# A change to a kernel

A Trainium2 kernel in Tile for eight cores. Each change is traced through the code before it is run; then its result is given, and at the end why.

## The inputs

From the reference program:

~~~python
D_MODEL = 1024
BATCH = 1
SEQ = 1024
DEPTH = 1
CHUNK = 64
Q_BLOCK = 128
SB_HEAD_DIM = 64
SB_HEADS = D_MODEL // 128
SB_WIDTH = SB_HEADS * SB_HEAD_DIM
SSM_WIDTH = D_MODEL // 2
SSM_GROUP = 16
SSM_GROUPS = SSM_WIDTH // SSM_GROUP
SSM_STATE = 64
N_MEM = 256
XA_HEADS = 4
XA_HEAD_DIM = D_MODEL // XA_HEADS
D_FF = 11 * D_MODEL // 4
CONV_WIDTH = 3
RMS_EPS = 1e-6
IN_WIDTH = 3 * SB_WIDTH + SSM_WIDTH + 2 * D_MODEL
kernel_name = "hybrid_stickbreak_s5_memxattn_convffn"
_drawn_inputs = setup_float32
def setup_float32(seed: int = 0) -> dict:
    key = jax.random.key(0)
    ks = jax.random.split(key, 32)
    L, D, G, P, C = DEPTH, D_MODEL, SSM_GROUPS, SSM_STATE, SSM_GROUP
    gain = lambda k: 1.0 + _normal(k, (L, D), 0.05)
    return {
        "x": _normal(ks[0], (BATCH, SEQ, D), 1.0),
        "mem": _normal(ks[1], (BATCH, N_MEM, D), 1.0),
        "norm_mix_pre": gain(ks[2]),
        "norm_mix_post": gain(ks[3]),
        "w_in": _normal(ks[4], (L, D, IN_WIDTH), D ** -0.5),
        "b_gate": _normal(ks[5], (L, 2 * D), 0.01),
        "ssm_a_re": -0.5 + _normal(ks[6], (L, G, P), 0.01),
        "ssm_a_im": jnp.pi * jnp.arange(P, dtype=jnp.float32)[None, None, :] + _normal(ks[7], (L, G, P), 0.01),
        "ssm_log_dt": jax.random.uniform(ks[8], (L, G), jnp.float32, math.log(1e-3), math.log(1e-1)),
        "ssm_b_re": _normal(ks[9], (L, G, P, C), (2 * C) ** -0.5),
        "ssm_b_im": _normal(ks[10], (L, G, P, C), (2 * C) ** -0.5),
        "ssm_c_re": _normal(ks[11], (L, G, C, P), (2 * P) ** -0.5),
        "ssm_c_im": _normal(ks[12], (L, G, C, P), (2 * P) ** -0.5),
        "ssm_d": _normal(ks[13], (L, SSM_WIDTH), 1.0),
        "ssm_w_glu": _normal(ks[14], (L, SSM_WIDTH, SSM_WIDTH), SSM_WIDTH ** -0.5),
        "ssm_b_glu": _normal(ks[15], (L, SSM_WIDTH), 0.01),
        "w_branch_attn": _normal(ks[16], (L, SB_WIDTH, D), SB_WIDTH ** -0.5),
        "w_branch_ssm": _normal(ks[17], (L, SSM_WIDTH, D), SSM_WIDTH ** -0.5),
        "w_out": _normal(ks[18], (L, D, D), D ** -0.5),
        "norm_xa_pre": gain(ks[19]),
        "norm_xa_post": gain(ks[20]),
        "norm_mem": gain(ks[21]),
        "xa_wq": _normal(ks[22], (L, D, D), D ** -0.5),
        "xa_wk": _normal(ks[23], (L, D, D), D ** -0.5),
        "xa_wv": _normal(ks[24], (L, D, D), D ** -0.5),
        "xa_wo": _normal(ks[25], (L, D, D), D ** -0.5),
        "norm_ffn_pre": gain(ks[26]),
        "norm_ffn_post": gain(ks[27]),
        "ffn_w_up": _normal(ks[28], (L, D, 2 * D_FF), D ** -0.5),
        "ffn_conv_w": _normal(ks[29], (L, CONV_WIDTH, 2 * D_FF), CONV_WIDTH ** -0.5),
        "ffn_conv_b": _normal(ks[30], (L, 2 * D_FF), 0.01),
        "ffn_w_down": _normal(ks[31], (L, D_FF, D), D_FF ** -0.5),
    }
def setup_float32(seed=0):
    import zlib
    import numpy as np
    out = dict(_drawn_inputs(seed))
    spreads = {}
    factors = {'b_gate': 8.0,
     'ssm_a_re': 64.0,
     'ssm_b_re': 3.708,
     'ssm_b_im': 3.676,
     'ssm_c_re': 3.647,
     'ssm_c_im': 3.682,
     'ssm_b_glu': 33.472,
     'ffn_conv_b': 7.978}
    for name, (base, spread) in spreads.items():
        noise = np.random.default_rng([zlib.crc32(name.encode()), seed]).standard_normal(out[name].shape)
        drawn = base * np.exp(spread * noise) if base else spread * noise
        out[name] = __import__('jax').numpy.asarray(drawn.astype(out[name].dtype))
    for name, factor in factors.items():
        out[name] = (out[name] * factor).astype(out[name].dtype)
    return out
def setup_inputs():
    return {k: jnp.asarray(v).astype(jnp.bfloat16) for k, v in setup_float32(0).items()}
~~~

## The kernel

This version passes the check below. Parts that the changes do not touch are left out, as marked.

~~~python
import numpy as np
import ml_dtypes
from concourse import mybir
import concourse.bass as bass
from concourse.libnrt import PhysicalAddress
from concourse.replica_groups import get_dma_mask_from_physical, logical_to_physical_core_id
AF = mybir.ActivationFunctionType
OP = mybir.AluOpType
BF = mybir.dt.bfloat16
F32 = mybir.dt.float32
AX = mybir.AxisListType
G8 = [list(range(8))]
EPS = 1e-6
MAGIC = 12582912.0
TWO_PI = 6.2831845
NT = 50 + 258
ARMS = 256
def input_shard_spec():
    a8 = ("core_a", "core_b", "hbm")
    ab = ("core_a", "core_b")
    return {
        "mem": (None, "hbm", None),
# ... lines 23 to 35 left out
    }
def _bf16_consts():
    ident = np.eye(128, dtype=np.float32)
    kk = np.arange(128)[:, None]
    cc = np.arange(128)[None, :]
    negtri = -(kk >= cc).astype(np.float32)
    negones = -np.ones((128, 128), np.float32)
    mask = np.where(kk >= cc, -30000.0, 0.0).astype(np.float32)
    return np.concatenate([ident, negtri, negones, mask], axis=1).astype(ml_dtypes.bfloat16)
def _f32_consts():
    top = (np.arange(128) < 64)[:, None]
    offs = [(0.0, -0.25), (0.25, 0.0), (0.5, 0.25), (0.25, 0.5), (0.5, 0.75), (0.75, 0.0)]
# ... lines 48 to 58 left out
def kernel(tc, ins, outs):
    nc = tc.nc
    V, A, PE, GP, SP = nc.vector, nc.scalar, nc.tensor, nc.gpsimd, nc.sync
    cb_d = nc.inline_tensor(_bf16_consts(), "cbf")
    cf_d = nc.inline_tensor(_f32_consts(), "cf32")
    nC = 50 + 50 + 129
    K = 1024
    zones = {"misc": [0, 25 * K], "w": [25 * K, 84 * K], "mn": [84 * K, 116 * K],
             "work": [116 * K, 207 * K + 800], "ffn": [116 * K, 207 * K], "xr": [84 * K, 100 * K], "late": [0, 0]}
    with tc.sbuf_pool(name="S", bufs=1) as S, tc.psum_pool(name="P", bufs=1) as P:
        def T(zone, name, shape, dt=BF, at=None):
            n = 1
            for s in shape[1:]:
                n *= s
            n *= 4 if dt == F32 else 2
            n = (n + 31) // 32 * 32
            if at is None:
                at = zones[zone][0]
                zones[zone][0] += n
                assert zones[zone][0] <= zones[zone][1], (zone, name, zones[zone])
            return S.tile(list(shape), dt, name=name, offset=at)
        def MM(name="mm", shape=(128, 512), dt=F32):
            return P.tile(list(shape), dt, name=name, tag="mm", bufs=4)
        def TP(name="tp"):
            return P.tile([128, 1024], BF, name=name, tag="tp", bufs=2)
        def ACC(name="acc"):
            return P.tile([128, 512], F32, name=name, tag="acc", bufs=2)
        def mm(out, l, r, s, e):
            PE.matmul(out, l, r, start=s, stop=e)
        def xchg(dst, src, rearrange=None, repeat=None, **kw):
            with tc.collective(replica_groups=G8, shared_outs=[dst[:]], sems=1) as cc:
                (r_,) = cc.sems
                if rearrange is not None:
                    n = cc.remote_dma_broadcast_einops(kw.pop("dview", dst[:]), src, remote_sem=r_, rearrange=rearrange, **kw)
                else:
                    n = cc.remote_dma_broadcast_einops(kw.pop("dview", dst[:]), src, remote_sem=r_, repeat=repeat)
                cc.wait_inc(r_, n, acquire=[dst[:]])
        cb = T("misc", "cb", [128, 512])
        ident, negtri, negones, maskm = [cb[:, i * 128:(i + 1) * 128] for i in range(4)]
# ... lines 98 to 102 left out
        negh = T("misc", "negh", [128, 8], F32)
        bhalf = T("misc", "bhalf", [128, 8], F32)
        ss = T("misc", "ss", [128, 48], F32)
        rs = T("misc", "rs", [128, 48], F32)
# ... lines 107 to 110 left out
        gB = [T("misc", f"gB{i}", [128, 1024]) for i in range(3)]
        gates = T("misc", "gates", [128, 8, 2, 128])
        yall = T("misc", "yall", [128, 4, 128])
        oall = T("misc", "oall", [128, 4, 128])
# ... lines 115 to 118 left out
        wglp = T("w", "wglp", [128, 4, 4, 128])
        wup0 = zones["w"][0]
        sp = T("w", "sp", [128, 4608])
        sps = T("w", "sps", [128, 3584])
        oT = T("w", "oT", [64, 1024])
        wdn = T("w", "wdn", [128, 3, 1024], at=wup0)
        wup = T("w", "wup", [128, 8, 704], at=wup0 + 6144)
        mn0 = zones["mn"][0]
        Mall = T("mn", "Mall", [128, 8, 8, 128], at=mn0)
        Nall = T("mn", "Nall", [128, 8, 1024], at=mn0 + 16 * K)
        xin = T("mn", "xin", [128, 8, 1024])
        junk = T("mn", "junk", [128, 1024])
        junk2 = T("mn", "junk2", [128, 1024])
        cf = T("mn", "cf", [128, nC])
        ph = T("mn", "ph", [128, 4, NT], F32)
        mag = T("mn", "mag", [128, 4, 50], F32)
        braw = T("mn", "braw", [128, 2, 4, 16])
        craw = T("mn", "craw", [64, 4, 64])
        rows_a = T("work", "rows_a", [16, 128])
        rows_c = T("work", "rows_c", [34, 128])
        rows_b = T("work", "rows_b", [4, 768])
        hT = T("work", "hT", [128, 8, 1024])
        wi = T("work", "wi", [128, 8, 4, 64])
        wg = T("work", "wg", [128, 8, 2, 128])
        dtl = T("work", "dtl", [128, 4])
        memt = T("mn", "memt", [128, 1024])
        zones["late"] = [zones["work"][0], zones["work"][0] + 16 * K]
        wq = T("work", "wq", [128, 8, 256])
        wk = T("work", "wk", [128, 8, 256])
        wv = T("work", "wv", [128, 8, 256])
        wo = T("work", "wo", [128, 2, 1024])
        kT = T("work", "kTv", [128, 4, 128])
        def rowsrc(ap):
            return ap.rearrange("(r c) -> r c", c=128)
        w_in = ins["w_in"][0].rearrange("(k p) n -> p k n", p=128)
# ... lines 154 to 156 left out
        A.dma_start(out=rows_a[8:12, :].rearrange("g (h p) -> g h p", h=2), in_=ins["ssm_a_re"][0].unsqueeze(1).to_broadcast([4, 2, 64]))
        A.dma_start(out=rows_a[12:16, :].rearrange("g (h p) -> g h p", h=2), in_=ins["ssm_a_im"][0].unsqueeze(1).to_broadcast([4, 2, 64]))
        A.dma_start(out=dtl[:], in_=ins["ssm_log_dt"][0:1, :].to_broadcast([128, 4]))
        A.dma_start(out=rows_a[0:8, :], in_=rowsrc(ins["norm_mix_pre"][0]))
        GP.dma_start(out=cb[:], in_=cb_d[:])
        GP.dma_start(out=cf[:], in_=cf_d[:])
        GP.memset(negh[:], -0.5)
        GP.memset(rows_b[:], 0.0)
        pid = SP.partition_id()
        for j in range(4):
            SP.dma_start(out=wi[:, :, j, :], in_=w_in[:, :, bass.ds(pid * 64 + 512 * j, 64)])
        SP.dma_start(out=braw[0:64, 0], in_=ins["ssm_b_re"][0].rearrange("g p c -> p g c"))
        SP.dma_start(out=braw[0:64, 1], in_=ins["ssm_b_im"][0].rearrange("g p c -> p g c"))
        SP.dma_start(out=craw[:, 0:2, :], in_=ins["ssm_c_re"][0].rearrange("g c p -> (g c) p").unsqueeze(1).to_broadcast([64, 2, 64]))
        SP.dma_start(out=craw[:, 2:4, :], in_=ins["ssm_c_im"][0].rearrange("g c p -> (g c) p").unsqueeze(1).to_broadcast([64, 2, 64]))
        SP.dma_start(out=rows_c[30:34, :].rearrange("g (s c) -> g s c", c=16), in_=ins["ssm_d"][0].rearrange("(g c) -> g c", c=16).unsqueeze(1).to_broadcast([4, 8, 16]))
        SP.dma_start(out=rows_c[0:8, :], in_=rowsrc(ins["norm_xa_pre"][0]))
        SP.dma_start(out=rows_c[8:16, :], in_=rowsrc(ins["norm_mem"][0]))
        SP.dma_start(out=rows_c[16:24, :], in_=rowsrc(ins["norm_ffn_pre"][0]))
        SP.dma_start(out=memt[:], in_=ins["mem"][0])
        for w_, nm in ((wk, "xa_wk"), (wv, "xa_wv"), (wq, "xa_wq")):
            SP.dma_start(out=w_[:], in_=ins[nm][0].rearrange("(k p) n -> p k n", p=128))
        SP.dma_start(out=wo[:], in_=ins["xa_wo"][0].rearrange("(k p) n -> p k n", p=128))
        SP.dma_start(out=rows_c[24:28, :].rearrange("k (r a) -> k r a", a=16), in_=ins["ssm_b_glu"][0].rearrange("(r k a) -> k r a", k=4, a=16))
        SP.dma_start(out=rows_c[28:30, :], in_=ins["b_gate"][0].rearrange("(s n) -> s n", s=2)[:, bass.ds(pid * 128, 128)])
        for s in range(2):
            SP.dma_start(out=wg[:, :, s, :], in_=w_in[:, :, bass.ds(pid * 128 + 2048 + 1024 * s, 128)])
        for (w_, nm) in ((wglu, "ssm_w_glu"), (wbs, "w_branch_ssm"), (wba, "w_branch_attn")):
# ... lines 185 to 189 left out
        SP.dma_start(out=wout[:], in_=ins["w_out"][0].rearrange("(k p) n -> p k n", p=128))
# ... lines 191 to 194 left out
        for gv in range(2):
            c0 = 2816 * gv
            SP.dma_start(out=rows_b[0:3, 384 * gv:384 * gv + 352], in_=cws[:, bass.ds(pid * 352 + c0, 352)])
            SP.dma_start(out=rows_b[3:4, 384 * gv:384 * gv + 352], in_=cbs[:, bass.ds(pid * 352 + c0, 352)])
        def rstd(dst, src, eps=EPS):
            V.tensor_scalar(src, src, 1.0 / 1024, eps, OP.mult, OP.add)
            GP.tensor_tensor(dst, src, negh[:, 0:1], OP.pow)
        with tc.manual_schedule(engines={mybir.EngineType.Activation}):
# ... lines 203 to 207 left out
            def xnorm(i):
                xi = xin[:, i, :]
                if i in (0, 2, 4, 5, 7):
                    A.activation(junk[:], xi, AF.Square, accum_out=ss[:, i:i + 1])
                else:
                    V.tensor_tensor_reduce(junk2[:], xi, xi, 1.0, 0.0, OP.mult, OP.add, ss[:, i:i + 1])
                rstd(rs[:, i:i + 1], ss[:, i:i + 1])
                V.tensor_scalar(xi, xi, rs[:, i:i + 1], None, OP.mult)
            def xtrans(g):
                for kp in range(4):
                    tp = TP()
                    tpv = tp[:].rearrange("p (b t) -> p b t", b=2)
                    for b in range(2):
                        for i in range(4):
                            PE.transpose(tpv[:, b, i * 128:(i + 1) * 128],
                                         xin[:, 4 * g + i, (2 * kp + b) * 128:(2 * kp + b + 1) * 128], ident)
                    for b in range(2):
                        k = 2 * kp + b
                        dst = hT[:, k, g * 512:(g + 1) * 512]
                        if b == 0:
                            A.activation(dst, tpv[:, b, :], AF.Copy, scale=g_mix[:, k:k + 1])
                        else:
                            V.tensor_scalar(dst, tpv[:, b, :], g_mix[:, k:k + 1], None, OP.mult)
            for i in range(8):
                xnorm(i)
            xtrans(0)
            dt, lr, fr, f8, r8, tm, den, wre, wim, t2, cre1, cim1 = [small[:, 4 * i:4 * i + 4] for i in range(12)]
# ... lines 235 to 264 left out
            QT = T("work", "QT", [128, 1024])
            KT = T("work", "KT", [128, 1024])
# ... lines 267 to 281 left out
            for c in range(2):
                for kb in range(4 * c + 3, -1, -1):
# ... lines 284 to 286 left out
                    order.append((c, kb))
            def zmm(ps, c, kb, w, stop):
                q0 = (c + 1) * 512 - w
                diag = kb >= 4 * c
                mm(ps[:, 0:w], KT[:, kb * 128:(kb + 1) * 128], QT[:, q0:q0 + w], True, stop and not diag)
                if diag:
                    mm(ps[:, 0:128], ident, maskm, False, stop)
# ... lines 294 to 364 left out
            V.tensor_scalar(cr[64:128], ct[64:128, 1], -1.0, None, OP.mult)
            def outer2(E, a_, b_, dst, ca, ia, cb_, ib):
                tav4 = a_[:].rearrange("p (g m c) -> p g m c", g=4, m=8)
                tbv4 = b_[:].rearrange("p (g m c) -> p g m c", g=4, m=8)
                for (tv, c__, ti) in ((tav4, ca, ia), (tbv4, cb_, ib)):
                    E.tensor_tensor(tv, c__.unsqueeze(2).to_broadcast([128, 4, 8, 16]),
                                    tx[:, :, 8 * ti:8 * ti + 8].unsqueeze(3).to_broadcast([128, 4, 8, 16]), OP.mult)
                E.tensor_tensor(dst, tav4, tbv4, OP.add)
# ... lines 373 to 427 left out
            V.tensor_tensor(ta[:], ysb[:], ysb[:], OP.mult)
            V.tensor_scalar(ta[:], ta[:], 4 * 0.044715, 1.0, OP.mult, OP.add)
            V.tensor_tensor(ta[:], ta[:], ysb[:], OP.mult)
            rstd(rs[:, 8:9], ss[:, 8:9])
            V.tensor_scalar(memt[:], memt[:], rs[:, 8:9], None, OP.mult)
            mT = T("xr", "mT", [128, 8, 128])
            tp = TP()
            for k in range(8):
                PE.transpose(tp[:, k * 128:(k + 1) * 128], memt[:, k * 128:(k + 1) * 128], ident)
            V.tensor_tensor(mT[:], tp[:].rearrange("p (k t) -> p k t", k=8), g_mem.unsqueeze(2).to_broadcast([128, 8, 128]), OP.mult)
            for kt in range(4):
                GP.tensor_copy(wglp[:, kt].rearrange("p k (r a) -> p k r a", a=16), wglu[:, kt, :].rearrange("p (r k a) -> p k r a", k=4, a=16))
            graw = T("xr", "graw", [128, 2, 1024])
            gsb = T("work", "gsb", [128, 8, 2, 128])
            for s in range(2):
                for g in range(2):
                    ps = MM("gps")
                    for k in range(8):
                        mm(ps[:], wg[:, k, s, :], hT[:, k, g * 512:(g + 1) * 512], k == 0, k == 7)
                    A.activation(graw[:, s, g * 512:(g + 1) * 512], ps[:], AF.Identity, scale=0.5, bias=bhalf[:, 4 + s:5 + s])
            wt = [T("xr", f"wt{i}", [128, 512]) for i in range(2)]
            yg = T("xr", "yg", [128, 8, 4, 16])
            yT = T("xr", "yT", [64, 1024])
            pat = dict(rearrange="R (k a) (S f) -> S R a k f", sizes=dict(a=16))
            oTv = oT[:].rearrange("p (r h i) -> p h r i", h=2, i=64)
            for c in range(2):
                oacc = ACC("oacc")
                for n_, kb in enumerate(range(0, 4 * c + 4)):
                    off_, w = spo[c, kb]
                    ps = MM("z2")
                    zmm(ps, c, kb, w, False)
                    last = (c, kb) not in sso
# ... lines 460 to 467 left out
                if c == 0:
                    for s in range(2):
                        A.activation(gsb[:, :, s, :].rearrange("p r (h i) -> p h r i", h=2),
                                     graw[:, s, :].rearrange("p (h r i) -> p h r i", h=2, i=64), AF.Tanh)
                    xchg(gates, gsb[:].rearrange("p r s i -> p (r s i)"), rearrange="R p (S f) -> S p R f",
                         dview=gates[:].rearrange("p r s i -> p r (s i)"))
                    A.activation(tb[:], ta[:], AF.Tanh, scale=2 * 0.7978845608028654)
                    for g in range(4):
                        gsl_ = slice(g * 128, (g + 1) * 128)
                        V.scalar_tensor_tensor(yg[:, :, g, :], tb[:, gsl_].rearrange("p (t c) -> p t c", t=8), 1.0,
                                               ysb[:, gsl_].rearrange("p (t c) -> p t c", t=8), OP.add, OP.mult)
                    tp = TP()
                    for q in range(4):
                        PE.transpose(tp[:, q * 128:(q + 1) * 128], yg[:, 2 * q:2 * q + 2].rearrange("p t g c -> p (t g c)"), ident)
                    yv = yT[:].rearrange("p (r h j q t) -> p h t q r j", h=2, j=8, q=4, t=2)
                    for t_ in range(2):
                        for h in range(2):
                            V.tensor_copy(yv[:, h, t_], tp[t_ * 64:t_ * 64 + 64, 0:512].rearrange("p (q h r j) -> p h q r j", q=4, h=2, j=8)[:, h])
                    xchg(yall, yT[:], dview=yall[:].rearrange_multi_partition("(r a) k f -> r a k f", a=16), **pat)
            xchg(oall, oT[:], dview=oall[:].rearrange_multi_partition("(r a) k f -> r a k f", a=16), **pat)
            ps = MM("kv")
            for i, w_ in enumerate((wk, wv)):
                for e in range(2):
                    o = ps[:, (2 * i + e) * 128:(2 * i + e + 1) * 128]
                    for k in range(8):
                        mm(o, w_[:, k, e * 128:(e + 1) * 128], mT[:, k, :], k == 0, k == 7)
            V.tensor_copy(kT[:].rearrange("p a b -> p (a b)"), ps[:])
            wqT = T("xr", "wqT", [128, 2, 8, 128])
            for e in range(2):
                tp = TP()
                for k in range(8):
                    PE.transpose(tp[:, k * 128:(k + 1) * 128], wq[:, k, e * 128:(e + 1) * 128], ident)
                V.tensor_copy(wqT[:, e].rearrange("p k d -> p (k d)"), tp[:])
            msl = T("work", "msl", [128, 8, 128])
            nsl = T("work", "nsl", [128, 1024])
            V.tensor_scalar(small[:, 52:60], g_xa, 1.0 / 16, None, OP.mult)
            for h in range(2):
                ps = MM("msl")
                for k4 in range(4):
                    k = 4 * h + k4
                    o = ps[:, k4 * 128:(k4 + 1) * 128]
                    mm(o, wqT[:, 0, k, :], kT[:, 0, :], True, False)
                    mm(o, wqT[:, 1, k, :], kT[:, 1, :], False, True)
                V.tensor_tensor(msl[:, 4 * h:4 * h + 4, :], ps[:].rearrange("p (k t) -> p k t", k=4),
                                small[:, 52 + 4 * h:56 + 4 * h].unsqueeze(2).to_broadcast([128, 4, 128]), OP.mult)
            for h in range(2):
                ps = MM("nsl")
                mm(ps[:], kT[:, 2, :], wo[:, 0, h * 512:(h + 1) * 512], True, False)
                mm(ps[:], kT[:, 3, :], wo[:, 1, h * 512:(h + 1) * 512], False, True)
                V.tensor_copy(nsl[:, h * 512:(h + 1) * 512], ps[:])
            mn_cc = tc.collective(replica_groups=G8, shared_outs=[Mall[:], Nall[:]], sems=2)
            cc_mn = mn_cc.__enter__()
            n_m = cc_mn.remote_dma_broadcast_einops(Mall[:].rearrange("p r k m -> p r (k m)"), msl[:].rearrange("p k m -> p (k m)"), remote_sem=cc_mn.sems[0], repeat="R p f -> S p R f")
            n_n = cc_mn.remote_dma_broadcast_einops(Nall[:], nsl[:], remote_sem=cc_mn.sems[1], repeat="R p f -> S p R f")
            for gv in range(2):
                SP.dma_start(out=wup[:, :, gv * 352:gv * 352 + 352],
                             in_=ins["ffn_w_up"][0].rearrange("(k p) n -> p k n", p=128)[:, :, bass.ds(pid * 352 + 2816 * gv, 352)])
            SP.dma_start(out=wdn[:, 0:2, :], in_=ins["ffn_w_down"][0, 0:256].rearrange("(k p) n -> p k n", p=128))
            SP.dma_start(out=wdn[0:96, 2, :], in_=ins["ffn_w_down"][0, 256:352])
            tp = TP()
            for b in range(6):
                PE.transpose(tp[:, 4 * b:4 * b + 4], rows_b[:, b * 128:(b + 1) * 128], ident[0:4, 0:4])
# ... lines 530 to 532 left out
            yh = T(fz, "yh", [128, 4, 128])
            osm = T(fz, "osm", [128, 4, 128])
            mgs = T(fz, "mgs", [128, 8, 128])
            mga = T(fz, "mga", [128, 8, 128])
            V.tensor_scalar(yh[:], yall[:], 0.5, None, OP.mult)
            ps = MM("glu")
            for b in range(4):
                for kt in range(4):
                    mm(ps[:, b * 128:(b + 1) * 128], wglp[:, kt, b, :], yall[:, kt, :], kt == 0, kt == 3)
            for b in range(4):
                A.activation(th[:, b, :], ps[:, b * 128:(b + 1) * 128], AF.Tanh, scale=0.5, bias=bhalf[:, b:b + 1])
            V.scalar_tensor_tensor(osm[:].rearrange("p a b -> p (a b)"), th[:].rearrange("p a b -> p (a b)"), 1.0,
                                   yh[:].rearrange("p a b -> p (a b)"), OP.add, OP.mult)
            for (w_, src, dst, s) in ((wbs, osm, mgs, 1), (wba, oall, mga, 0)):
                for h in range(2):
                    ps = MM("br")
                    for b in range(4):
                        for kt in range(4):
# ... lines 551 to 557 left out
            gf = [T(fz, f"gf{i}", [128, 512]) for i in range(2)]
            def half(t, h):
                return t[:, h * 512:(h + 1) * 512]
            def tree(s4, t2, rows, n, eps, dst):
                if n == 4:
                    V.tensor_tensor(t2[rows, 0:1], s4[rows, 0:1], s4[rows, 1:2], OP.add)
                    V.tensor_scalar(t2[rows, 1:2], s4[rows, 2:3], t2[rows, 0:1], eps, OP.add, OP.add)
                else:
                    V.tensor_scalar(t2[rows, 1:2], s4[rows, 0:1], eps, None, OP.add)
                V.tensor_tensor(s4[rows, n - 1:n], s4[rows, n - 1:n], t2[rows, 1:2], OP.add)
                GP.tensor_tensor(dst, s4[rows, n - 1:n], negh[rows, 0:1], OP.pow)
            def post(accp, res, gb, dst, si, rows=slice(0, 128), eps=EPS):
                s4, t2 = ss[:, si:si + 4], ss[:, si + 4:si + 6]
                for q in range(4):
                    h, o = divmod(q, 2)
                    A.activation(jk[h][rows, o * 256:o * 256 + 256], accp[q][rows, 0:256], AF.Square, scale=1.0 / 32, accum_out=s4[rows, q:q + 1])
                    V.tensor_tensor(gf[h][rows, o * 256:o * 256 + 256], accp[q][rows, 0:256], gb[rows, q * 256:(q + 1) * 256], OP.mult)
                r_ = rs[rows, si:si + 1]
                tree(s4, t2, rows, 4, eps, r_)
                for h in range(2):
                    V.scalar_tensor_tensor(dst[rows, h * 512:(h + 1) * 512], gf[h][rows, :], r_, res[rows, h * 512:(h + 1) * 512], OP.mult, OP.add)
            ALL = slice(0, 128)
            def presq(xn, si):
                s4, t2 = ss[:, si:si + 4], ss[:, si + 4:si + 6]
                for h in range(2):
                    A.activation(jk[h][:], half(xn, h), AF.Square, scale=1.0 / 32, accum_out=s4[:, h:h + 1])
                tree(s4, t2, ALL, 2, EPS, rs[:, si:si + 1])
                return rs[:, si:si + 1]
            macc = [MM("macc") for q in range(4)]
            for q in range(4):
                for k in range(8):
                    mm(macc[q][:, 0:256], mga[:, k, :], wout[:, k, q * 256:(q + 1) * 256], k == 0, k == 7)
            post(macc, xown, gB[0], x1, 10, eps=4 * EPS)
            h2T = T(fz, "h2T", [128, 8, 128])
            tp = TP()
            for k in range(8):
                PE.transpose(tp[:, k * 128:(k + 1) * 128], x1[:, k * 128:(k + 1) * 128], ident)
                if k == 3:
                    A.activation(h2T[:, 0:4, :].rearrange("p k t -> p (k t)"), tp[:, 0:512], AF.Copy)
            V.tensor_copy(h2T[:, 4:8, :].rearrange("p k t -> p (k t)"), tp[:, 512:1024])
            rs2 = presq(x1, 16)
            cc_mn.wait_inc(cc_mn.sems[0], n_m, acquire=[Mall[:]])
            pexp = T(fz, "pexp", [128, 8, 128])
            pT = T(fz, "pT", [128, 8, 128])
            nmx, nb, sm = sm2[:, 0:4], sm2[:, 4:8], sm2[:, 8:12]
            for hh_ in range(2):
# ... lines 604 to 621 left out
                V.tensor_copy(pT[:, 4 * hh_:4 * hh_ + 4, :].rearrange("p a b -> p (a b)"), tp[:, 0:512])
            cc_mn.wait_inc(cc_mn.sems[1], n_n, acquire=[Nall[:]])
            mn_cc.__exit__(None, None, None)
            xacc = [MM("xacc") for q in range(4)]
            for q in range(4):
                for k in range(8):
                    mm(xacc[q][:, 0:256], pT[:, k, :], Nall[:, k, q * 256:(q + 1) * 256], k == 0, k == 7)
            post(xacc, x1, gB[1], x2, 22)
            rs3 = presq(x2, 28)
            h3h = T(fz, "h3h", [128, 1024])
            h3T = [T(fz, f"h3T{j}", [128, 2, 128]) for j in range(4)]
            h3a = [T(fz, f"h3a{j}", [128, 8, 2, 128]) for j in range(4)]
            for h in range(2):
                V.tensor_scalar(half(h3h, h), half(x2, h), rs3, None, OP.mult)
            for j in range(4):
                if j % 2 == 0:
                    tp = TP()
                for e in range(2):
                    k = 2 * j + e
                    PE.transpose(tp[:, (k % 4) * 128:(k % 4 + 1) * 128], h3h[:, k * 128:(k + 1) * 128], ident)
                    tv = tp[:, (k % 4) * 128:(k % 4 + 1) * 128]
                    if e == 0:
                        V.tensor_scalar(h3T[j][:, e, :], tv, g_ffn[:, k:k + 1], None, OP.mult)
                    else:
                        A.activation(h3T[j][:, e, :], tv, AF.Copy, scale=g_ffn[:, k:k + 1])
            with tc.collective(replica_groups=G8, shared_outs=[h3a[j][:] for j in range(4)], sems=4) as cc:
                ns = []
                for j in range(4):
                    ns.append(cc.remote_dma_broadcast_einops(h3a[j][:].rearrange("p r e t -> p r (e t)"), h3T[j][:].rearrange("p e t -> p (e t)"),
                                                             remote_sem=cc.sems[j], repeat="R p f -> S p R f"))
                for j in range(4):
                    cc.wait_inc(cc.sems[j], ns[j], acquire=[h3a[j][:]])
            rowsb = [128, 128, 96]
            U = [T(fz, f"U{b}", [128, 1026]) for b in range(6)]
            act = T(fz, "act", [128, 3, 1024])
            cc_ = [T(fz, f"cc{b}", [128, 512]) for b in range(6)]
            t1_ = [T(fz, f"t1{b}", [128, 512]) for b in range(2)]
            t0_ = [T(fz, f"t0{b}", [128, 512]) for b in range(2)]
            for b in range(6):
                GP.memset(U[b][:, 0:2], 0.0)
            bo = [0, 1, 2, 3, 4, 5]
            def wcol(b):
                gv, j = divmod(b, 3)
                return gv * 352 + j * 128, rowsb[j]
            for h in range(2):
                pss = {}
# ... lines 668 to 674 left out
                for n_, b in enumerate(bo):
# ... lines 676 to 681 left out
                    p_ = pss[b][0:m, :]
                    def wc(t):
                        return cw[0:m, 4 * b + t:4 * b + t + 1]
                    u_ = U[b]
# ... lines 686 to 693 left out
                    if 1 <= n_ <= 3:
                        cg = cc_[n_ - 1][0:rowsb[n_ - 1], :]
                        A.activation(cg, cg, AF.Gelu_apprx_tanh)
                    if gv == 1:
                        V.tensor_tensor(act[0:m, j, 512 * h:512 * h + 512], cc_[j][0:m, :], cc, OP.mult)
            og = T("ffn", "og", [128, 8, 1024], at=mn0)
            GP.memset(og[:], 0.0)
            fin = T("ffn", "fin", [128, 1024])
            part = [[T(fz, f"pt{h}{q}", [128, 8, 4, 64]) for q in range(2)] for h in range(2)]
            recv = [[T("ffn", f"rc{h}{q}", [128, 8, 4, 64], at=mn0 + 16 * K + (2 * h + q) * 4 * K) for q in range(2)] for h in range(2)]
            def down(h, q):
                for b4 in range(4):
                    b = 4 * q + b4
                    ps = MM("dn") if h == 0 else ACC("dn")
                    for j in range(3):
                        m = rowsb[j]
                        mm(ps[:], wdn[0:m, j, b * 128:(b + 1) * 128], act[0:m, j, 512 * h:512 * h + 512], j == 0, j == 2)
                    dst = part[h][q][:, :, b4, :]
                    pv = ps[:].rearrange("p (s i) -> p s i", i=64)
                    if b % 2 == 0:
                        A.activation(dst, pv, AF.Copy)
                    else:
                        V.tensor_copy(dst, pv)
            def send(cc, h, q):
                return cc.remote_dma_broadcast_einops(recv[h][q][:].rearrange("p r b i -> p r (b i)"), part[h][q][:].rearrange("p s b i -> p (s b i)"),
                                                      remote_sem=cc.sems[q], rearrange="R p (S f) -> S p R f")
            def sums(h):
                rows = slice(64 * h, 64 * h + 64)
                fa = [MM("facc") for q in range(4)]
                for q in range(2):
                    for b4 in range(4):
                        b = 4 * q + b4
                        for r in range(8):
                            mm(fa[b // 2][rows, (b % 2) * 128:(b % 2) * 128 + 128], recv[h][q][:, r, b4, :], ident, r == 0, r == 7)
                return fa
            def final(h, fa):
                post(fa, x2, gB[2], fin, 34 + 6 * h, rows=slice(64 * h, 64 * h + 64))
            def chip_phys(arm, r):
                base = arm.logical - arm.logical % 8
                return logical_to_physical_core_id(base + r, arm.node_id_4) % 128
            def gather(cc, h):
                rows = slice(64 * h, 64 * h + 64)
                for arm in tc.SwitchCoreId([mybir.EngineType.Pool], n=ARMS):
                    dst = chip_phys(arm, 0)
                    pa = PhysicalAddress.from_phys(dst, node_id=arm.node_id_4)
                    me = arm.logical % 8
                    cc.remote_dma(og[rows, me, :], fin[rows, :], remote_sem=cc.sems[h], pid=pa.pnc, routing_id=pa.rid,
                                  dma_engine_mask=get_dma_mask_from_physical(arm.pa.phys, dst))
                    if me == 0:
                        total = sum(get_dma_mask_from_physical(chip_phys(arm, r), dst).bit_count() for r in range(8))
                        cc.wait_inc(cc.sems[h], total, acquire=[og[rows]])
                SP.dma_start(out=outs[0][0, 512 * h:512 * h + 512].rearrange("(r p) n -> p r n", p=64), in_=og[rows])
            for h in range(2):
                with tc.collective(replica_groups=G8, shared_outs=[recv[h][q][:] for q in range(2)], sems=2) as cc:
                    ns = []
                    for q in range(2):
                        down(h, q)
                        ns.append(send(cc, h, q))
                        if h == 1 and q == 0:
                            fa0 = sums(0)
                        if h == 1 and q == 1:
                            final(0, fa0)
                    for q in range(2):
                        cc.wait_inc(cc.sems[q], ns[q], acquire=[recv[h][q][:]])
            with tc.collective(replica_groups=G8, shared_outs=[og[:]], sems=2) as cc:
                gather(cc, 0)
                final(1, sums(1))
                gather(cc, 1)
~~~

## The check

Each version is built for the chip and then run in the instruction-level simulator with its race detector on. The run must end, and the outputs must be finite and agree with the reference within bounds. A version can fail by a data race, a semaphore race, a deadlock, NaN or inf, wrong values, a read of memory that it has not written, or a refusal by the build. The simulator fills memory that was never written with NaN and refuses most reads of bytes that still belong to an earlier tile. Tile gives a tile its slot at its first write; tiles of one tag take their slots in the order in which the code first writes them, while other ready work may be reordered; a deadlock over slots is found when the kernel is built.

## Change 1, to the kernel above

~~~diff
--- before.py
+++ after.py
@@ -64,7 +64,7 @@
     nC = 50 + 50 + 129
     K = 1024
     zones = {"misc": [0, 25 * K], "w": [25 * K, 84 * K], "mn": [84 * K, 116 * K],
-             "work": [116 * K, 207 * K + 800], "ffn": [116 * K, 207 * K], "xr": [84 * K, 100 * K], "late": [0, 0]}
+             "work": [116 * K, 207 * K + 800], "ffn": [116 * K + 11264, 207 * K], "xr": [84 * K, 100 * K], "late": [0, 0]}
     with tc.sbuf_pool(name="S", bufs=1) as S, tc.psum_pool(name="P", bufs=1) as P:
         def T(zone, name, shape, dt=BF, at=None):
             n = 1
@@ -85,6 +85,10 @@
             return P.tile([128, 512], F32, name=name, tag="acc", bufs=2)
         def mm(out, l, r, s, e):
             PE.matmul(out, l, r, start=s, stop=e)
+        def fill(n, src):
+            ps = ACC("warm")
+            for i in range(n):
+                mm(ps[:], src[:, 0:128], src[:, 0:512], True, True)
         def xchg(dst, src, rearrange=None, repeat=None, **kw):
             with tc.collective(replica_groups=G8, shared_outs=[dst[:]], sems=1) as cc:
                 (r_,) = cc.sems
@@ -122,7 +126,6 @@
         sps = T("w", "sps", [128, 3584])
         oT = T("w", "oT", [64, 1024])
         wdn = T("w", "wdn", [128, 3, 1024], at=wup0)
-        wup = T("w", "wup", [128, 8, 704], at=wup0 + 6144)
         mn0 = zones["mn"][0]
         Mall = T("mn", "Mall", [128, 8, 8, 128], at=mn0)
         Nall = T("mn", "Nall", [128, 8, 1024], at=mn0 + 16 * K)
@@ -134,10 +137,12 @@
         mag = T("mn", "mag", [128, 4, 50], F32)
         braw = T("mn", "braw", [128, 2, 4, 16])
         craw = T("mn", "craw", [64, 4, 64])
+        work0 = zones["work"][0]
+        hT = T("work", "hT", [128, 8, 1024])
+        wup = T("work", "wup", [128, 8, 704], at=work0)
         rows_a = T("work", "rows_a", [16, 128])
         rows_c = T("work", "rows_c", [34, 128])
         rows_b = T("work", "rows_b", [4, 768])
-        hT = T("work", "hT", [128, 8, 1024])
         wi = T("work", "wi", [128, 8, 4, 64])
         wg = T("work", "wg", [128, 8, 2, 128])
         dtl = T("work", "dtl", [128, 4])
@@ -211,7 +216,8 @@
                     A.activation(junk[:], xi, AF.Square, accum_out=ss[:, i:i + 1])
                 else:
                     V.tensor_tensor_reduce(junk2[:], xi, xi, 1.0, 0.0, OP.mult, OP.add, ss[:, i:i + 1])
-                rstd(rs[:, i:i + 1], ss[:, i:i + 1])
+                GP.tensor_scalar(ss[:, i:i + 1], ss[:, i:i + 1], 1.0 / 1024, EPS, OP.mult, OP.add)
+                GP.tensor_tensor(rs[:, i:i + 1], ss[:, i:i + 1], negh[:, 0:1], OP.pow)
                 V.tensor_scalar(xi, xi, rs[:, i:i + 1], None, OP.mult)
             def xtrans(g):
                 for kp in range(4):
@@ -228,6 +234,7 @@
                             A.activation(dst, tpv[:, b, :], AF.Copy, scale=g_mix[:, k:k + 1])
                         else:
                             V.tensor_scalar(dst, tpv[:, b, :], g_mix[:, k:k + 1], None, OP.mult)
+            fill(12, cb[:])
             for i in range(8):
                 xnorm(i)
             xtrans(0)
@@ -430,7 +437,7 @@
             V.tensor_tensor(ta[:], ta[:], ysb[:], OP.mult)
             rstd(rs[:, 8:9], ss[:, 8:9])
             V.tensor_scalar(memt[:], memt[:], rs[:, 8:9], None, OP.mult)
-            mT = T("xr", "mT", [128, 8, 128])
+            mT = T("work", "mT", [128, 8, 128])
             tp = TP()
             for k in range(8):
                 PE.transpose(tp[:, k * 128:(k + 1) * 128], memt[:, k * 128:(k + 1) * 128], ident)
@@ -445,10 +452,15 @@
                     for k in range(8):
                         mm(ps[:], wg[:, k, s, :], hT[:, k, g * 512:(g + 1) * 512], k == 0, k == 7)
                     A.activation(graw[:, s, g * 512:(g + 1) * 512], ps[:], AF.Identity, scale=0.5, bias=bhalf[:, 4 + s:5 + s])
+            for gv in range(2):
+                SP.dma_start(out=wup[:, :, gv * 352:gv * 352 + 352],
+                             in_=ins["ffn_w_up"][0].rearrange("(k p) n -> p k n", p=128)[:, :, bass.ds(pid * 352 + 2816 * gv, 352)])
             wt = [T("xr", f"wt{i}", [128, 512]) for i in range(2)]
             yg = T("xr", "yg", [128, 8, 4, 16])
             yT = T("xr", "yT", [64, 1024])
             pat = dict(rearrange="R (k a) (S f) -> S R a k f", sizes=dict(a=16))
+            gyo = tc.collective(replica_groups=G8, shared_outs=[gates[:], yall[:], oall[:]], sems=3)
+            cc = gyo.__enter__()
             oTv = oT[:].rearrange("p (r h i) -> p h r i", h=2, i=64)
             for c in range(2):
                 oacc = ACC("oacc")
@@ -469,8 +481,8 @@
                     for s in range(2):
                         A.activation(gsb[:, :, s, :].rearrange("p r (h i) -> p h r i", h=2),
                                      graw[:, s, :].rearrange("p (h r i) -> p h r i", h=2, i=64), AF.Tanh)
-                    xchg(gates, gsb[:].rearrange("p r s i -> p (r s i)"), rearrange="R p (S f) -> S p R f",
-                         dview=gates[:].rearrange("p r s i -> p r (s i)"))
+                    n_g = cc.remote_dma_broadcast_einops(gates[:].rearrange("p r s i -> p r (s i)"), gsb[:].rearrange("p r s i -> p (r s i)"),
+                                                         remote_sem=cc.sems[0], rearrange="R p (S f) -> S p R f")
                     A.activation(tb[:], ta[:], AF.Tanh, scale=2 * 0.7978845608028654)
                     for g in range(4):
                         gsl_ = slice(g * 128, (g + 1) * 128)
@@ -483,21 +495,26 @@
                     for t_ in range(2):
                         for h in range(2):
                             V.tensor_copy(yv[:, h, t_], tp[t_ * 64:t_ * 64 + 64, 0:512].rearrange("p (q h r j) -> p h q r j", q=4, h=2, j=8)[:, h])
-                    xchg(yall, yT[:], dview=yall[:].rearrange_multi_partition("(r a) k f -> r a k f", a=16), **pat)
-            xchg(oall, oT[:], dview=oall[:].rearrange_multi_partition("(r a) k f -> r a k f", a=16), **pat)
-            ps = MM("kv")
-            for i, w_ in enumerate((wk, wv)):
-                for e in range(2):
-                    o = ps[:, (2 * i + e) * 128:(2 * i + e + 1) * 128]
-                    for k in range(8):
-                        mm(o, w_[:, k, e * 128:(e + 1) * 128], mT[:, k, :], k == 0, k == 7)
-            V.tensor_copy(kT[:].rearrange("p a b -> p (a b)"), ps[:])
+                    n_y = cc.remote_dma_broadcast_einops(yall[:].rearrange_multi_partition("(r a) k f -> r a k f", a=16), yT[:], remote_sem=cc.sems[1], **pat)
+            n_o = cc.remote_dma_broadcast_einops(oall[:].rearrange_multi_partition("(r a) k f -> r a k f", a=16), oT[:], remote_sem=cc.sems[2], **pat)
+            cc.wait_inc(cc.sems[1], n_y, acquire=[yall[:]])
+            cc.wait_inc(cc.sems[0], n_g, acquire=[gates[:]])
+            cc.wait_inc(cc.sems[2], n_o, acquire=[oall[:]])
+            gyo.__exit__(None, None, None)
             wqT = T("xr", "wqT", [128, 2, 8, 128])
             for e in range(2):
                 tp = TP()
                 for k in range(8):
                     PE.transpose(tp[:, k * 128:(k + 1) * 128], wq[:, k, e * 128:(e + 1) * 128], ident)
                 V.tensor_copy(wqT[:, e].rearrange("p k d -> p (k d)"), tp[:])
+            def kv(i, w_):
+                ps = MM("kv")
+                for e in range(2):
+                    o = ps[:, e * 128:(e + 1) * 128]
+                    for k in range(8):
+                        mm(o, w_[:, k, e * 128:(e + 1) * 128], mT[:, k, :], k == 0, k == 7)
+                V.tensor_copy(kT[:, 2 * i:2 * i + 2].rearrange("p a b -> p (a b)"), ps[:, 0:256])
+            kv(0, wk)
             msl = T("work", "msl", [128, 8, 128])
             nsl = T("work", "nsl", [128, 1024])
             V.tensor_scalar(small[:, 52:60], g_xa, 1.0 / 16, None, OP.mult)
@@ -510,18 +527,9 @@
                     mm(o, wqT[:, 1, k, :], kT[:, 1, :], False, True)
                 V.tensor_tensor(msl[:, 4 * h:4 * h + 4, :], ps[:].rearrange("p (k t) -> p k t", k=4),
                                 small[:, 52 + 4 * h:56 + 4 * h].unsqueeze(2).to_broadcast([128, 4, 128]), OP.mult)
-            for h in range(2):
-                ps = MM("nsl")
-                mm(ps[:], kT[:, 2, :], wo[:, 0, h * 512:(h + 1) * 512], True, False)
-                mm(ps[:], kT[:, 3, :], wo[:, 1, h * 512:(h + 1) * 512], False, True)
-                V.tensor_copy(nsl[:, h * 512:(h + 1) * 512], ps[:])
             mn_cc = tc.collective(replica_groups=G8, shared_outs=[Mall[:], Nall[:]], sems=2)
             cc_mn = mn_cc.__enter__()
             n_m = cc_mn.remote_dma_broadcast_einops(Mall[:].rearrange("p r k m -> p r (k m)"), msl[:].rearrange("p k m -> p (k m)"), remote_sem=cc_mn.sems[0], repeat="R p f -> S p R f")
-            n_n = cc_mn.remote_dma_broadcast_einops(Nall[:], nsl[:], remote_sem=cc_mn.sems[1], repeat="R p f -> S p R f")
-            for gv in range(2):
-                SP.dma_start(out=wup[:, :, gv * 352:gv * 352 + 352],
-                             in_=ins["ffn_w_up"][0].rearrange("(k p) n -> p k n", p=128)[:, :, bass.ds(pid * 352 + 2816 * gv, 352)])
             SP.dma_start(out=wdn[:, 0:2, :], in_=ins["ffn_w_down"][0, 0:256].rearrange("(k p) n -> p k n", p=128))
             SP.dma_start(out=wdn[0:96, 2, :], in_=ins["ffn_w_down"][0, 256:352])
             tp = TP()
@@ -535,12 +543,21 @@
             mgs = T(fz, "mgs", [128, 8, 128])
             mga = T(fz, "mga", [128, 8, 128])
             V.tensor_scalar(yh[:], yall[:], 0.5, None, OP.mult)
-            ps = MM("glu")
+            gps_ = MM("glu")
             for b in range(4):
                 for kt in range(4):
-                    mm(ps[:, b * 128:(b + 1) * 128], wglp[:, kt, b, :], yall[:, kt, :], kt == 0, kt == 3)
+                    mm(gps_[:, b * 128:(b + 1) * 128], wglp[:, kt, b, :], yall[:, kt, :], kt == 0, kt == 3)
+            kv(1, wv)
+            for h in range(2):
+                ps = MM("nsl")
+                mm(ps[:], kT[:, 2, :], wo[:, 0, h * 512:(h + 1) * 512], True, False)
+                mm(ps[:], kT[:, 3, :], wo[:, 1, h * 512:(h + 1) * 512], False, True)
+                V.tensor_copy(nsl[:, h * 512:(h + 1) * 512], ps[:])
+            n_n = cc_mn.remote_dma_broadcast_einops(Nall[:], nsl[:], remote_sem=cc_mn.sems[1], repeat="R p f -> S p R f")
             for b in range(4):
-                A.activation(th[:, b, :], ps[:, b * 128:(b + 1) * 128], AF.Tanh, scale=0.5, bias=bhalf[:, b:b + 1])
+                A.activation(th[:, b, :], gps_[:, b * 128:(b + 1) * 128], AF.Tanh, scale=0.5, bias=bhalf[:, b:b + 1])
+            for k in range(8):
+                A.activation(wup[:, k, :], wup[:, k, :], AF.Copy, scale=g_ffn[:, k:k + 1])
             V.scalar_tensor_tensor(osm[:].rearrange("p a b -> p (a b)"), th[:].rearrange("p a b -> p (a b)"), 1.0,
                                    yh[:].rearrange("p a b -> p (a b)"), OP.add, OP.mult)
             for (w_, src, dst, s) in ((wbs, osm, mgs, 1), (wba, oall, mga, 0)):
@@ -587,6 +604,7 @@
             for q in range(4):
                 for k in range(8):
                     mm(macc[q][:, 0:256], mga[:, k, :], wout[:, k, q * 256:(q + 1) * 256], k == 0, k == 7)
+            fill(7, mga[:].rearrange("p k t -> p (k t)"))
             post(macc, xown, gB[0], x1, 10, eps=4 * EPS)
             h2T = T(fz, "h2T", [128, 8, 128])
             tp = TP()
@@ -626,6 +644,7 @@
             for q in range(4):
                 for k in range(8):
                     mm(xacc[q][:, 0:256], pT[:, k, :], Nall[:, k, q * 256:(q + 1) * 256], k == 0, k == 7)
+            fill(14, pT[:].rearrange("p k t -> p (k t)"))
             post(xacc, x1, gB[1], x2, 22)
             rs3 = presq(x2, 28)
             h3h = T(fz, "h3h", [128, 1024])
@@ -633,17 +652,15 @@
             h3a = [T(fz, f"h3a{j}", [128, 8, 2, 128]) for j in range(4)]
             for h in range(2):
                 V.tensor_scalar(half(h3h, h), half(x2, h), rs3, None, OP.mult)
-            for j in range(4):
-                if j % 2 == 0:
-                    tp = TP()
-                for e in range(2):
-                    k = 2 * j + e
+                tp = TP()
+                for k in range(4 * h, 4 * h + 4):
                     PE.transpose(tp[:, (k % 4) * 128:(k % 4 + 1) * 128], h3h[:, k * 128:(k + 1) * 128], ident)
-                    tv = tp[:, (k % 4) * 128:(k % 4 + 1) * 128]
-                    if e == 0:
-                        V.tensor_scalar(h3T[j][:, e, :], tv, g_ffn[:, k:k + 1], None, OP.mult)
+                for j in range(2):
+                    if h == 0:
+                        V.tensor_copy(h3T[j][:].rearrange("p e t -> p (e t)"), tp[:, j * 256:j * 256 + 256])
                     else:
-                        A.activation(h3T[j][:, e, :], tv, AF.Copy, scale=g_ffn[:, k:k + 1])
+                        A.activation(h3T[2 + j][:].rearrange("p e t -> p (e t)"), tp[:, j * 256:j * 256 + 256], AF.Copy)
+            fill(6, h3h[:])
             with tc.collective(replica_groups=G8, shared_outs=[h3a[j][:] for j in range(4)], sems=4) as cc:
                 ns = []
                 for j in range(4):
@@ -658,7 +675,10 @@
             t1_ = [T(fz, f"t1{b}", [128, 512]) for b in range(2)]
             t0_ = [T(fz, f"t0{b}", [128, 512]) for b in range(2)]
             for b in range(6):
-                GP.memset(U[b][:, 0:2], 0.0)
+                A.activation(U[b][:, 0:2], ident[:, 0:2], AF.Copy, scale=0.0)
+            og = T("ffn", "og", [128, 8, 1024], at=mn0)
+            for r in range(8):
+                A.activation(og[:, r, :], gB[0][:], AF.Copy, scale=0.0)
             bo = [0, 1, 2, 3, 4, 5]
             def wcol(b):
                 gv, j = divmod(b, 3)
@@ -696,10 +716,8 @@
                         A.activation(cg, cg, AF.Gelu_apprx_tanh)
                     if gv == 1:
                         V.tensor_tensor(act[0:m, j, 512 * h:512 * h + 512], cc_[j][0:m, :], cc, OP.mult)
-            og = T("ffn", "og", [128, 8, 1024], at=mn0)
-            GP.memset(og[:], 0.0)
             fin = T("ffn", "fin", [128, 1024])
-            part = [[T(fz, f"pt{h}{q}", [128, 8, 4, 64]) for q in range(2)] for h in range(2)]
+            part = [[T(fz, f"pt{h}{q}", [128, 8, 4, 64], at=None if (h, q) == (1, 1) else wup0 + 6144 + (2 * h + q) * 4096) for q in range(2)] for h in range(2)]
             recv = [[T("ffn", f"rc{h}{q}", [128, 8, 4, 64], at=mn0 + 16 * K + (2 * h + q) * 4 * K) for q in range(2)] for h in range(2)]
             def down(h, q):
                 for b4 in range(4):
@@ -716,15 +734,16 @@
                         V.tensor_copy(dst, pv)
             def send(cc, h, q):
                 return cc.remote_dma_broadcast_einops(recv[h][q][:].rearrange("p r b i -> p r (b i)"), part[h][q][:].rearrange("p s b i -> p (s b i)"),
-                                                      remote_sem=cc.sems[q], rearrange="R p (S f) -> S p R f")
+                                                      remote_sem=cc.sems[2 * h + q], rearrange="R p (S f) -> S p R f")
             def sums(h):
                 rows = slice(64 * h, 64 * h + 64)
                 fa = [MM("facc") for q in range(4)]
                 for q in range(2):
+                    V.tensor_tensor(recv[h][q][:, 0:4], recv[h][q][:, 0:4], recv[h][q][:, 4:8], OP.add)
                     for b4 in range(4):
                         b = 4 * q + b4
-                        for r in range(8):
-                            mm(fa[b // 2][rows, (b % 2) * 128:(b % 2) * 128 + 128], recv[h][q][:, r, b4, :], ident, r == 0, r == 7)
+                        for r in range(4):
+                            mm(fa[b // 2][rows, (b % 2) * 128:(b % 2) * 128 + 128], recv[h][q][:, r, b4, :], ident, r == 0, r == 3)
                 return fa
             def final(h, fa):
                 post(fa, x2, gB[2], fin, 34 + 6 * h, rows=slice(64 * h, 64 * h + 64))
@@ -737,25 +756,27 @@
                     dst = chip_phys(arm, 0)
                     pa = PhysicalAddress.from_phys(dst, node_id=arm.node_id_4)
                     me = arm.logical % 8
-                    cc.remote_dma(og[rows, me, :], fin[rows, :], remote_sem=cc.sems[h], pid=pa.pnc, routing_id=pa.rid,
+                    cc.remote_dma(og[rows, me, :], fin[rows, :], remote_sem=cc.sems[4 + h], pid=pa.pnc, routing_id=pa.rid,
                                   dma_engine_mask=get_dma_mask_from_physical(arm.pa.phys, dst))
                     if me == 0:
                         total = sum(get_dma_mask_from_physical(chip_phys(arm, r), dst).bit_count() for r in range(8))
-                        cc.wait_inc(cc.sems[h], total, acquire=[og[rows]])
+                        cc.wait_inc(cc.sems[4 + h], total, acquire=[og[rows]])
                 SP.dma_start(out=outs[0][0, 512 * h:512 * h + 512].rearrange("(r p) n -> p r n", p=64), in_=og[rows])
-            for h in range(2):
-                with tc.collective(replica_groups=G8, shared_outs=[recv[h][q][:] for q in range(2)], sems=2) as cc:
-                    ns = []
-                    for q in range(2):
-                        down(h, q)
-                        ns.append(send(cc, h, q))
-                        if h == 1 and q == 0:
-                            fa0 = sums(0)
-                        if h == 1 and q == 1:
-                            final(0, fa0)
-                    for q in range(2):
-                        cc.wait_inc(cc.sems[q], ns[q], acquire=[recv[h][q][:]])
-            with tc.collective(replica_groups=G8, shared_outs=[og[:]], sems=2) as cc:
+            with tc.collective(replica_groups=G8, shared_outs=[recv[h][q][:] for h in range(2) for q in range(2)] + [og[:]], sems=6) as cc:
+                ns = {}
+                for q in range(2):
+                    down(0, q)
+                    ns[0, q] = send(cc, 0, q)
+                down(1, 0)
+                ns[1, 0] = send(cc, 1, 0)
+                for q in range(2):
+                    cc.wait_inc(cc.sems[q], ns[0, q], acquire=[recv[0][q][:]])
+                fa0 = sums(0)
+                down(1, 1)
+                ns[1, 1] = send(cc, 1, 1)
+                final(0, fa0)
                 gather(cc, 0)
+                for q in range(2):
+                    cc.wait_inc(cc.sems[2 + q], ns[1, q], acquire=[recv[1][q][:]])
                 final(1, sums(1))
                 gather(cc, 1)
~~~

### Trace

1. The hunks, in order.
   - The `ffn` zone starts 11264 bytes later.
   - `fill` is new: tag `acc`, matmuls never read.
   - `wup` moves from `wup0 + 6144` to `work0`, over `hT`, which is now first in `work`.
   - `xnorm` scales `ss` on GpSimd; `fill(12, cb)` is added.
   - `mT` moves from `xr` to `work`.
   - The `wup` load comes earlier.
   - Three `xchg` calls become one collective, `gyo`, with 3 semaphores.
   - `kv` is split; `nsl` and its send come later; `gps_` is renamed.
   - `wup` is scaled by `g_ffn`, and the `h3T` scaling goes.
   - Fills of 7, 14 and 6 are added.
   - `U` edges and `og` are zeroed on ScalarE.
   - `part` gets addresses; `recv` is folded in place.
   - The last collectives merge, with 6 semaphores.

2. `wup` is 8·704·2 = 11264 bytes at 116K. The `ffn` zone starts at 116K + 11264, so no ffn tile touches it. `hT` covers work offsets 0 to 16384. Does anything read `hT` after the `wup` load? The last printed reader is `mm(ps[:], wg[:, k, s, :], hT[...])`, directly above the load. The later zmm uses `KT` and `QT`. The load is ordered after the last accessor of `hT`.

3. The ffn budget: the base loses 11264 bytes. Three `part` tiles of 8·4·64·2 = 4096 leave it, 12288 in all, so the end falls by 1024. Do they fit at `wup0 + 6144`? They cover 6144–10240, 10240–14336 and 14336–18432. `wdn` ends at 6144. `sp` + `sps` + `oT` are 9216 + 7168 + 2048 = 18432, so the last `part` ends exactly where `oT` ends. Those three tiles are dead after the attention and its send.

4. `mT` adds 2048 bytes to `work`. Lines 235–264, 267–281, 294–364 and 373–427 are left out, so the total against `207 * K + 800` cannot be formed. The limit itself is unchanged, which leaves a risk of the zone assert and no proof.

5. Do early ffn tiles land on operands that `kv(1, wv)` still needs? Work offsets: `wi` from 18432, `wg` from 22528, `dtl` from 26624, `wq` 26656–30752, `wk` to 34848, `wv` to 38944, `wo` to 43040, `kT` to 44064. The printed old ffn tiles total 82112 of 93184 bytes, so hidden ones take at most 11072. `yh`, the only printed ffn tile written before `kv(1, wv)`, therefore starts no later than 22336 and ends by 23360. That is below `wv`. `th`, `osm`, `mgs` and later tiles are first written after `nsl` has read `wo`. No operand is lost.

6. `Mall` covers 84K–100K, the whole `xr` zone. A late `kv(1, wv)` reads `mT`, but `mT` is now in `work`. `wqT` has its last read in the `msl` matmuls, before the mn collective is entered.

7. PSUM slots: `gps_`, `kv`, and two `nsl` use the four `mm` slots. `gps_` is released by the four Tanh activations, which precede "br" in the code and need nothing from "br". `kv` opens its e=1 group after e=0 has finished. The Trainium skill says first_mm clears bits and not data, so the finished columns survive. `kT[:, 2 * i:2 * i + 2]` takes 256 columns; `msl` needs 0 and 1, `nsl` 2 and 3. All are written first.

8. `fill` reads 512 columns of `cb` (512), and of `mga`, `pT` and `h3h` (1024 each), all written before. The `acc` tile has writers on one engine only and is then free. With `macc` or `xacc` holding four `mm` slots, `acc` is separate.

9. `gyo`: sends on sems 0, 1, 2; waits `n_y` on 1, `n_g` on 0, `n_o` on 2. Every core issues all three sends before the first wait, so there is no cycle. `yh` and the branch matmuls come after the acquires. In mn, both sends precede their waits, one increment stream per semaphore.

10. The scaling fold: `wup[:, k, :]` row p is input 128k + p, matching `g_ffn[:, k]`. For h=0, tp columns 0–255 are k=0,1 into `h3T[0]`, 256–511 into `h3T[1]`; for h=1, k=4..7 go into `h3T[2]` and `h3T[3]`. Nothing is scaled twice.

11. The zeroing: `ident` and `gB[0]` are written and finite, so scale 0.0 gives zero. `og` covers `Mall`, whose score readers come earlier. The new xnorm operands are SBUF columns, legal on GpSimd, with negh already set.

12. `sums`: `recv[:, 0:4] += recv[:, 4:8]` has out identical to in0 and runs after the acquire. The matmuls then take r = 0..3 and stop at 3: all eight ranks are counted once. The bf16 rounding of pair sums is small.

13. The last collective: sends use sems 0–3, gathers 4 and 5. Core 0 waits in `gather(cc, 0)` for all cores' `fin[0:64]`, which depends only on half-0 sends. Could a core be held by core 0 there? No: half 0 needs sends (0,0) and (0,1), issued before any wait. `og` is zeroed before the collective is entered, so arrivals follow. The h=1 rows 64–127 are disjoint from the read of rows 0–63. `down(1, q)` uses `acc`, so `fa0` can hold all four `mm` slots until `final(0, fa0)`.

14. No fault follows from the printed lines. The riskiest new access is the `wup` load over `hT`, closed by the last gate matmul above it. The unformed `work` total is the chief remaining doubt. The forecast is a pass.

Verdict before the run: it passes the check (chance of passing: 76 in 100).

### Result

The version passed the check.

## Why change 1 passed

A near version read memory that it had not written, or went out of bounds:

~~~text
concourse.bass_interp.WorkerFailure: Worker process crashed during simulation: 2 (exit code 1), 3 (exit code 1), 4 (exit code 1), 5 (exit code 1), 6 (exit code 1), 7 (exit code 1), 8 (exit code 1)
Worker 2 raised RuntimeError: Attempt to read data for sbuf tensor og_1618 (id: 130) accessed memory that's potentially conflicting with
- Mall_129 (line 79, id: 34)
(The other workers' errors are in this exception's `raised`, and on stderr.)
~~~

From that version to this one (the hunks that bear on the fault; 7 others are left out):

~~~diff
--- before.py
+++ after.py
@@ -677,4 +677,7 @@
             for b in range(6):
                 A.activation(U[b][:, 0:2], ident[:, 0:2], AF.Copy, scale=0.0)
+            og = T("ffn", "og", [128, 8, 1024], at=mn0)
+            for r in range(8):
+                A.activation(og[:, r, :], gB[0][:], AF.Copy, scale=0.0)
             bo = [0, 1, 2, 3, 4, 5]
             def wcol(b):
@@ -714,5 +717,4 @@
                     if gv == 1:
                         V.tensor_tensor(act[0:m, j, 512 * h:512 * h + 512], cc_[j][0:m, :], cc, OP.mult)
-            og = T("ffn", "og", [128, 8, 1024], at=mn0)
             fin = T("ffn", "fin", [128, 1024])
             part = [[T(fz, f"pt{h}{q}", [128, 8, 4, 64], at=None if (h, q) == (1, 1) else wup0 + 6144 + (2 * h + q) * 4096) for q in range(2)] for h in range(2)]
~~~

The easiest place to break was the `og` tile, placed `at=mn0` over `Mall`. Every rank's `fin` rows go only to `chip_phys(arm, 0)`, so only the core with `me == 0` gets remote writes into its `og`. Yet `SP.dma_start(out=outs[0][0, ...], in_=og[rows])` stands outside the switch and runs on all eight cores. On the other seven, `og` needs a local writer first.

The near version created `og` after the activation loop and wrote it nowhere locally. Its message, a read of `og_1618` conflicting with `Mall_129`, comes from worker 2, and the crash list names workers 2 to 8, seven of eight. They are likely the seven non-receiving cores, and the output DMA is the only printed reader of `og`. Those bytes still belonged to `Mall`.

Here `A.activation(og[:, r, :], gB[0][:], AF.Copy, scale=0.0)` for r = 0..7 writes all 8·1024 columns, replacing `GP.memset(og[:], 0.0)`, which protected the original kernel. It comes after the score work that uses `Mall`. It also precedes the collective listing `og[:]` in `shared_outs`, so on the receiving core the zeros come before the arriving rows. The deciding rule, from the check and the message, is that most reads of bytes still belonging to an earlier tile are refused, as this read of `og` was.

The trace in hindsight. The forecast was right. No conclusion of a step is false here. Steps 9 and 13 do speak of waits as points that hold a core, which is loose: by default `cc.wait_inc` only announces a count and holds no engine, and this core's later accesses to the acquired buffers, such as the output DMA's read of `og[rows]`, wait for it. Steps 11 and 13 touch the deciding line: they show that zeroing is finite, follows the readers of `Mall` and precedes arrivals. They miss its purpose, that seven cores read an `og` nobody else fills, and step 14 names the `wup` load as riskiest instead. Step 4's open `work` total is settled: the build accepted it. Step 5's bound of 22336 assumes `fz` names the `ffn` zone, whose lines are left out; its 82112 recounts correctly on that assumption. Step 11 takes `gB[0]` as loaded and finite from left-out lines, which the clean run supports.

To carry over. When a zero fill of a gather buffer is moved or replaced, check each core that reads the buffer but receives nothing: it needs a local write of every byte it reads, after the earlier tile's last use and before remote rows arrive.
